# A change to a kernel

A Trainium2 kernel in raw Bass. Each change is traced through the code before it is run; then its result is given, and at the end why.

## The inputs

From the reference program:

~~~python
D_MODEL = 1024
BATCH = 1
SEQ = 256
DEPTH = 2
MEM_LEN = 256
N_EVEN = (DEPTH + 1) // 2
N_ODD = DEPTH // 2
MIX_WIDTH = D_MODEL
A_WIDTH = MIX_WIDTH // 2
A_CONV = 3
B_WIDTH = MIX_WIDTH - A_WIDTH
POOL_WINDOWS = (2, 4, 8, 16)
B_GROUP = B_WIDTH // len(POOL_WINDOWS)
IN_COLS = 3 * A_WIDTH + B_WIDTH
C_CONV = 31
XATTN_HEADS = 4
XATTN_HEAD_DIM = D_MODEL // XATTN_HEADS
D_FF = ((8 * D_MODEL // 3 + 255) // 256) * 256
N_EXPERTS = 8
TOP_K = 2
D_FF_EXPERT = 7 * D_MODEL // 2
EPS = 1e-6
HEAD_DIM = 64
ROPE_DIM = HEAD_DIM // 4
ROPE_THETA = 500000.0
NORM_EPS = 1e-6
NEG_INF = -1e30
FORCE_SCORE = 1e6
MOBA_HEADS = D_MODEL // (2 * HEAD_DIM)
MOBA_BLOCK = 256
MOBA_TOPK = 3
MOBA_QCHUNK = 32
DIFF_HEADS = D_MODEL // (4 * HEAD_DIM)
DIFF_VDIM = 2 * HEAD_DIM
DIFF_QCHUNK = 128
MOBA_W = MOBA_HEADS * HEAD_DIM
DIFF_QK_W = DIFF_HEADS * 2 * HEAD_DIM
DIFF_V_W = DIFF_HEADS * DIFF_VDIM
EVEN_IN = 3 * MOBA_W + 2 * DIFF_QK_W + DIFF_V_W
EVEN_MIX = MOBA_W + DIFF_V_W
def setup_inputs(seed=0):
    out = dict(first_inputs(seed))
    for name, value in second_inputs(seed + 1).items():
        if name != "x":
            out[name + "_2"] = value
    return out
def setup_inputs(seed=0):
    import zlib
    import numpy as np
    out = dict(_drawn_inputs(seed))
    spreads = {}
    factors = {'ev_pool_scale': 3.487,
     'od_ln_g': 2.895,
     'od_ln_b': 3.144,
     'xa_norm': 8.0,
     'xa_norm_mem': 3.671,
     'norm1_g_2': 8.0,
     'norm2_g_2': 4.464,
     'final_g_2': 8.281,
     'ev_lambda_2': 8.0,
     'ev_subln_g_2': 8.0,
     'od_cmp_pos_2': 5.312,
     'od_cmp_b1_2': 52.304,
     'od_cmp_b2_2': 64.0,
     'moe_bg_2': 8.0,
     'moe_be_2': 8.0}
    for name, (base, spread) in spreads.items():
        noise = np.random.default_rng([zlib.crc32(name.encode()), seed]).standard_normal(out[name].shape)
        drawn = base * np.exp(spread * noise) if base else spread * noise
        out[name] = jnp.asarray(drawn.astype(out[name].dtype))
    for name, factor in factors.items():
        out[name] = (out[name] * factor).astype(out[name].dtype)
    return out
~~~

## The kernel

This version passes the check below. Parts that the changes do not touch are left out, as marked.

~~~python
from contextlib import ExitStack
import concourse.bass as bass
import numpy as np
from concourse import mybir
F32 = mybir.dt.float32
I32 = mybir.dt.int32
BF16 = mybir.dt.bfloat16
ALU = mybir.AluOpType
ACT = mybir.ActivationFunctionType
AX = mybir.AxisListType
P = 128
T = 256
TC = T // P
D = 1024
KD = D // P
# ... lines 16 to 23 left out
E2, E2_FF = 16, 256
EG, EPG = 4, 4
HD = 64
MOBA_H, DIFF_H, NSA_H, NSA_KV = 8, 4, 16, 4
# ... lines 28 to 38 left out
def _lay(**parts):
    at = 0
    for name, n in parts.items():
        CONST[name] = (at, n)
        at += n
# ... lines 44 to 50 stand in the diff
HP, QP = P // 2, P // 4
CAPS = [3 * QP if i < PAIRED else HP for i in range(E1)]
# ... lines 53 to 58 left out
GROUP_CAP = 3 * QP
DEAL = 4
GROUP_CAPS = [GROUP_CAP, GROUP_CAP, HP, HP]
GROUP_MOST = [T, T // 2, T // 3, T // 4]
GROUP_MORE = [(g, at, min(P, n - at + 1 & ~1)) for g, (n, cap) in enumerate(zip(GROUP_MOST, GROUP_CAPS)) for at in range(cap, n, P)]
def shape_constants():
    c = np.zeros((P, NCONST), np.float32)
    def put(name, a):
        at, n = CONST[name]
        c[:, at:at + n] = np.asarray(a, np.float32).reshape(P, n)
    p = np.arange(P)
    pos = (np.arange(TC)[None, :] * P + p[:, None])
# ... lines 71 to 76 stand in the diff
    for m in range(P):
        if m % HD < half:
# ... lines 79 to 81 left out
    put("rot", rot)
    for b in range(2):
        put(f"dup{b}", (p[:, None] == p[None, :] % HD + HD * b))
    inv = (np.float32(THETA) ** (-np.arange(0, ROPE, 2, dtype=np.float32) / np.float32(ROPE))).astype(np.float32)
    ang = (np.arange(T, dtype=np.float32)[:, None] * inv[None, :]).astype(np.float32)
# ... lines 87 to 140 left out
        self.b, self.n, self.freed, self.before = b, n, freed, before
# ... lines 142 to 149 left out
def stacked_blocks_kernel(nc, A, consts_dram, counts_dram, slots_dram, out):
    with ExitStack() as ctx:
        def sb(name, shape, dt=F32):
            return ctx.enter_context(nc.sbuf_tensor(name, shape, dt))[:]
# ... lines 154 to 157 left out
        xn = sb("xn", [P, KD, T])
        memT = sb("memT", [P, KD, T])
# ... lines 160 to 167 left out
        ones = sb("ones", [P, P])
        mean_of = sb("mean_of", [P, P])
        roots = sb("roots", [P, 3, 2 * DIFF_H])
# ... lines 171 to 175 left out
        router2 = sb("router2", [P, 2, KD, EG + E2])
        gate_w = sb("gate_w", [P, KD, 3 * NSA_H])
        cmp_w2 = sb("cmp_w2", [P, 2, CMP_F // P, HD])
        rowbias = sb("rowbias", [1, 2, EG + E2])
        b2v = sb("b2v", [1, HD])
        lamrow = sb("lamrow", [1, 4, HD])
        lam = sb("lam", [P, 8])
# ... lines 183 to 188 stand in the diff
        gates = sb("gates", [P, TC, 3 * NSA_H])
        mx = sb("mx", [P, 4, TC])
# ... lines 191 to 219 left out
        PBUF = 4
# ... lines 221 to 263 left out
        x_group = [xn[:, :, i * GROUP_CAP:(i + 1) * GROUP_CAP] for i in range(2)]
        x_group.append(memT.rearrange("p k t -> p (k t)")[:, D + T:].rearrange("p (k n) -> p k n", k=KD))
        x_group.append(zf[:, at_z + 5 * EG:at_z + 5 * EG + KD * GROUP_CAP].rearrange("p (k n) -> p k n", k=KD))
# ... lines 267 to 272 left out
        g_ith = kT[:, 7, 24:24 + EG * EG].rearrange("p (i g) -> p i g", i=EG)
        g_prod = kT[:, 7, 176:176 + TC * EG * EG].rearrange("p (c i g) -> p c i g", c=TC, i=EG)
# ... lines 275 to 280 stand in the diff
        def ada_acc(a):
            home = sq.rearrange("p k t -> p (k t)") if a.in_sq else att
            return home[:, a.i % 2 * WBLK:(a.i % 2 + 1) * WBLK]
        mixed = xn
        PSB = [ctx.enter_context(nc.psum_tensor(f"bank{b}", [P, 512], F32))[:] for b in range(8)]
        def con(name):
            at, n = CONST[name]
            return const[:, at:at + n]
# ... lines 289 to 297 left out
        bank_full = [sem(f"bank_full{b}") for b in range(8)]
        bank_free = [sem(f"bank_free{b}") for b in range(8)]
# ... lines 300 to 317 left out
        root_ready = sem("root_ready")
# ... lines 319 to 350 left out
        xtok_ready = sem("xtok_ready")
        gather_ready = sem("gather_ready")
        gathered = sem("gathered")
# ... lines 354 to 394 left out
        def fill(b, freed=None):
# ... lines 396 to 403 left out
        def fill_turn(freed=None):
            turn_at[0] = (turn_at[0] + 1) % 4
            return fill(turn_at[0], freed)
# ... lines 407 to 435 left out
        def col_load(W, at, n=WBLK, to=0):
            src = W[:, at:at + n].rearrange("(k p) n -> p k n", p=P)
            return lambda b: (kblk(b)[:, :, to:to + n], src)
        def row_load(W, at, n=WBLK, to=0):
# ... lines 440 to 467 left out
        def linear(W, c0, n, done, beside=None, starts=None):
# ... lines 469 to 480 left out
        def token_linear(W, c0, n, done, beside=None):
# ... lines 482 to 493 left out
        def root_of(st, freed, bank=None):
# ... lines 495 to 499 left out
        def norm(h_at, to_xn=True, shifted=False, freed=None, bank=None):
            st = Stage()
            st.h, st.raw = h_at, None
            st.sq = count(sq_ready, 4)
            st.xn = count(xn_ready, KD) if to_xn else None
            st.scaled = count(scaled_ready, KD) if shifted else None
            if freed is None:
                freed = (scaled_ready, st.scaled + KD) if shifted else (xn_ready, st.xn + KD)
            root_of(st, freed, bank)
            sum_of(st)
            return st
# ... lines 511 to 515 left out
        def column_norm(h_at, raw, bank=None):
            st = Stage()
            st.h, st.sq, st.xn, st.scaled = h_at, count(sq_ready, 4), None, None
            root_of(st, (var_ready, counted(var_ready) + 1), bank)
            st.sum, st.added = count(sum_ready, 1), 0
            st.raw, st.raws = raw, count(raw_ready, 4)
            return st
        def raw_units(st, units, banks):
            st.raw_units = [(b, u, [f, fill(bank, f.freed)]) for (b, u, f), bank in zip(units, banks)]
            b, u, fills = st.raw_units[-1]
# ... lines 526 to 693 left out
        def cross(l, h_at, kv, beside, beside_out=None):
# ... lines 695 to 747 left out
        route1.fill = fill_turn()
        route1.n, route1.comb = count(route_ready, 1), counted(comb_ready)
        route1.step, route1.turn = count(route_step, 2), count(logits_copied, 1)
# ... lines 751 to 774 left out
        def four_fills(sem):
            return [fill_turn((sem, count(sem, 1) + 1)) for _ in range(4)]
# ... lines 777 to 809 left out
        twin.sq, twin.xn, twin.scaled = count(sq_ready, 4), count(xn_ready, KD), count(scaled_ready, KD)
        twin.spread = count(spread_ready, 1)
        root_of(twin, (evened, counted(evened) + 2))
        twin.again = fill_turn((h_ready, twin.h + 4))
        count(h_ready, 4)
# ... lines 815 to 821 stand in the diff
            st.xtok = four_fills(xtok_ready)
            r.xtok = counted(xtok_ready)
            r.sort_fill = fill_turn()
            r.slots, r.sort, r.most = count(slots_landed, 16), count(sort_ready, 1), count(most_ready, 1)
            r.take = count(gather_ready, 2)
            st.groups, st.steps, st.blocks_begin = [], [], len(blocks)
            st.sg, st.before, st.paired, st.width = counted(sg_ready), [], False, GROUP_CAP
            st.gather = four_fills(gathered) + four_fills(gathered)
            r.weights_fill, r.weights = fill_turn((weights_ready, count(weights_ready, 1) + 1)), counted(weights_ready)
            r.comb = counted(comb_ready)
            r.pos_fills = [fill_turn((comb_ready, count(comb_ready, 1) + 1)) for _ in range(EG // 2)]
# ... lines 833 to 903 left out
        def rope_linear(W, c0, n, raw=None):
# ... lines 905 to 955 left out
        od2.norm = norm(moe2[0].h, shifted=True, freed=(evened, counted(evened) + 2))
# ... lines 957 to 977 left out
        for st in od2.kv:
# ... lines 979 to 998 left out
        for i, st in enumerate(od2.cmp):
# ... lines 1000 to 1019 left out
        for i, st in enumerate(od2.cmp):
# ... lines 1021 to 1066 left out
        def _(sp):
# ... lines 1068 to 1113 left out
            for st in moe2:
# ... lines 1115 to 1128 left out
                with sp.If(sp.value_load(most2[0:1, st.l:st.l + 1], min_val=0, max_val=T) > GROUP_CAP):
                    for b in blocks[at - SLOTS:at]:
                        released(b)
                    for m, (g, at_slot, w) in enumerate(GROUP_MORE):
                        of = sp.value_load(order2[0:1, st.l * EG + g:st.l * EG + g + 1], min_val=0, max_val=EG - 1)
# ... lines 1134 to 1162 left out
        def _(pe):
            def open_bank(f):
                if f.before is not None:
                    pe.wait_ge(*f.before.freed)
                return PSB[f.b]
# ... lines 1168 to 1181 left out
            def shifted_unit(st, i, ready=None, middle=None):
                b, u, fills = st.raw_units[i]
# ... lines 1184 to 1196 left out
            def raws(st):
                return lambda k: pe.wait_ge(raw_ready, st.raws + k // 2 + 1)
# ... lines 1199 to 1232 left out
            def normed(st):
                return lambda k: pe.wait_ge(xn_ready, st.xn + k + 1)
# ... lines 1235 to 1252 left out
            def pe_mean_squares(st, n=10):
                if n:
                    busy(st.idle, n)
                pe.wait_ge(sum_ready, st.sum + 1)
                ps = open_bank(st.fill)
                for c in range(TC):
                    for j in range(2):
                        mm = nc.tensor.matmul(ps[:, c:c + 1], sq[:, j, c * P:(c + 1) * P], mean_of[:, 0:1],
                                              start=j == 0, stop=j == 1)
                mm.then_inc(bank_full[st.fill.b], 1)
# ... lines 1263 to 1268 left out
            def pe_norm(st, n=10):
                pe_mean_squares(st, n)
                pe_roots(st)
                busy(st.idle, 4 if st.scaled is not None else 2)
# ... lines 1273 to 1390 left out
            def pe_memory_kv(st, of=None):
                def ready(k):
# ... lines 1393 to 1413 left out
            def gate_up(x, of=None):
                landed(x.gate)
                landed(x.up)
                for j, f in enumerate(x.units):
                    ps = open_bank(f)
                    src = xn if of is None or j >= 2 else of.raw
                    ready = None if of is None else {0: raws(of), 2: normed(of)}.get(j)
# ... lines 1421 to 1657 left out
            def scatter_slots(st, ready):
                for f in st.y:
                    pe.wait_ge(*f.freed)
                pe.wait_ge(scatter_ready, ready)
# ... lines 1662 to 1681 left out
            def ada_sums(adas):
                for a in adas:
                    pe.wait_ge(ada_ready, a.n + 1)
                    ps = open_bank(a.fill)
# ... lines 1686 to 1698 stand in the diff
                for c in range(TC):
                    mm = nc.tensor.transpose(PSB[st.fill.b][:, T + c * n:T + (c + 1) * n], logit_rows[0:n, c * P:(c + 1) * P],
                                             ident[0:n, 0:n])
                mm.then_inc(logits_turned, 1)
            def pe_spread(fills, x):
                for u, f in enumerate(fills):
# ... lines 1705 to 1710 left out
            def tokens_by_row(fills, route, n, x=xn):
                for i, f in enumerate(fills):
                    if i == 1:
                        turn_logits(route, n)
                    ps = open_bank(f)
                    for k in range(4):
                        mm = nc.tensor.transpose(ps[:, k * P:(k + 1) * P],
                                                 x[:, i % 2 * 4 + k, i // 2 * P:(i // 2 + 1) * P], ident)
                    mm.then_inc(bank_full[f.b], 1)
            def count_tokens(st, chosen, n):
# ... lines 1721 to 1723 left out
                for i, parts in enumerate(([(earlier, 0)], [(ones[:], 0), (earlier, 1)], [(ones[:], 0), (ones[:], 1)])):
                    for m, (w, c) in enumerate(parts):
                        mm = nc.tensor.matmul(ps[:, i * n:(i + 1) * n], w, chosen[:, c, :],
# ... lines 1727 to 1736 stand in the diff
                pe.wait_ge(gather_ready, r.take + 1)
                for k, f in enumerate(st.gather):
                    ps = open_bank(f)
                    for c in range(TC):
                        mm = nc.tensor.matmul(ps[:, 0:EG * GROUP_CAP].rearrange("p (g n) -> p g n", g=EG),
                                              xn_tok[:, c, k * P:(k + 1) * P], g_take[:, :, c, 0:GROUP_CAP],
# ... lines 1743 to 1783 left out
            def pe_excess(st):
                l = st.l
                done, copied, made = excess_product[l], excess_copied[l], excess_made[l]
                pe.wait_ge(most_ready, st.route.most + 1)
# ... lines 1788 to 1953 left out
            pe.wait_ge(xtok_ready, 4)
# ... lines 1955 to 1998 left out
            def twin_spread():
                pe.wait_ge(root_ready, twin.root + 1)
# ... lines 2001 to 2004 left out
            shifted_unit(twin, 0, raws(twin), twin_means)
            twin_turn()
            shifted_unit(twin, 1, None, twin_spread)
            pe_linear(r[1], xn, normed(twin))
            rotate(r[0], 0)
            pe_linear(r[2], xn, None)
# ... lines 2011 to 2016 stand in the diff
            rotate(r[2], 8)
            scores, rest = pe_maps(ev2.att)
# ... lines 2019 to 2036 left out
            pe.wait_ge(root_ready, ev2.heads.root + 1)
# ... lines 2038 to 2095 left out
                        mm = nc.tensor.matmul(ps[:, at:at + QP], part_hid[:, i, o, fc * P:(fc + 1) * P], con("fold"),
                                              start=True, stop=True)
# ... lines 2098 to 2156 left out
        def _(act):
            def full(f):
                act.wait_ge(bank_full[f.b], f.n)
                return PSB[f.b]
# ... lines 2161 to 2165 left out
            def root(st, n=TC):
                act.wait_ge(var_ready, st.var + 1)
                nc.scalar.activation(roots[:, 1, 0:n], roots[:, 0, 0:n], ACT.Sqrt).then_inc(std_ready, 1)
            def shift_rows(st, shift):
                for k in range(KD):
                    act.wait_ge(scaled_ready, st.scaled + k + 1)
                    nc.scalar.activation(xn[:, k, :], xn[:, k, :], ACT.Identity, bias=shift(k)).then_inc(xn_ready, 1)
            def copy_unit(st, dst, i, scale=None, of=None):
                b, u, f = st.units[i]
                d = dst(i)
                if of is not None and i < 2:
                    act.wait_ge(evened, of.even + i + 1)
# ... lines 2178 to 2180 left out
                if scale is None:
                    nc.scalar.copy(d, ps).then_inc(f.freed[0], 1)
                else:
                    nc.scalar.activation(d, ps, ACT.Copy, scale=scale).then_inc(f.freed[0], 1)
            def copy_shifted(st, to, scale=1.0):
                for i, (b, u, fills) in enumerate(st.raw_units):
                    act.wait_ge(evened, st.even + i + 1)
                    for c, f in enumerate(fills):
                        ins = nc.scalar.activation(to[:, 2 * i + c, :], full(f)[:, 0:T], ACT.Identity, scale=scale,
                                                   bias=shift_out[:, i, c:c + 1])
                    ins.then_inc(fills[0].freed[0], 1)
# ... lines 2192 to 2198 left out
            def act_attention(st, q_unit):
                def exps(j):
                    act.wait_ge(score_ready, st.score + j.i + 1)
                    p = p_att[:, j.i % PBUF]
                    for c in range(TC):
                        ins = nc.scalar.activation(p[:, c, 0:j.W], p[:, c, 0:j.W], ACT.Exp,
                                                   bias=mx[:, j.i % PBUF, c:c + 1], accum_out=den[:, j.i % PBUF, c:c + 1])
# ... lines 2206 to 2213 left out
                def output(j):
                    if j.last:
# ... lines 2216 to 2220 left out
                        nc.scalar.copy(dst, ps).then_inc(mix_ready, 1)
# ... lines 2222 to 2235 left out
            def act_maps(st):
                units = st.units
                def exps(u):
                    for half, f in enumerate(u.late_fill):
                        act.wait_ge(score_ready, st.score + 3 * u.i + half + 1)
                        for s in range(2):
                            at = 4 + 2 * half + s
                            ins = nc.scalar.activation(u.late[half][:, s, :], PSB[f.b][:, s * T:(s + 1) * T], ACT.Exp,
                                                       bias=u.less[:, at:at + 1], accum_out=u.mass[:, at:at + 1])
# ... lines 2245 to 2247 left out
                def turned(u):
                    for r, f in enumerate(u.turn):
                        nc.scalar.copy(u.pT[:, r * 2 * T:(r + 1) * 2 * T], full(f)).then_inc(probT_ready, 1)
                def output(u):
# ... lines 2252 to 2255 left out
                    nc.scalar.copy(dst, ps).then_inc(mix_ready, 1)
# ... lines 2257 to 2278 left out
            def act_gates(units, first=0, last=None, w=T, of=None):
                for i in range(first, len(units) if last is None else last):
                    if of is not None and i < 2:
                        act.wait_ge(evened, of.even + i + 1)
# ... lines 2283 to 2286 left out
            def act_turned(st, x, paired=None):
# ... lines 2288 to 2292 left out
                nc.scalar.copy(hid[:, x.c % 2, :, 0:w], ps[:, 0:HC * at].rearrange("p (j t) -> p j t", j=HC)[:, :, 0:w])\
                    .then_inc(bank_free[x.turn.b], 1)
# ... lines 2295 to 2302 left out
            def copy_places(st, w):
                nc.scalar.copy(scatter[0:w, :], full(st.place)[0:w, 0:T]).then_inc(scatter_ready, 1)
            def act_doubles(st):
                for d, x in enumerate(st.doubles):
# ... lines 2307 to 2314 left out
                    else:
# ... lines 2316 to 2318 left out
                        if x.up_part is not None:
                            act.wait_ge(*x.two.tile[2])
                            act.wait_ge(*x.two.tile[3])
                            nc.scalar.copy(y_upper, PSB[x.two.fill.b][HP:P, :]).then_inc(up_parted, 1)
# ... lines 2323 to 2327 left out
            def copy_triple_y(st):
                y0, y1 = st.y
                full(y0)
                nc.scalar.copy(y_slot[0:3 * QP, 0:512], PSB[y0.b][0:3 * QP, :])
                nc.scalar.copy(y_slot[HP:3 * QP, 512:D], PSB[y0.b][3 * QP:P, :]).then_inc(y_ready, 1)
                nc.scalar.copy(y_upper, full(y1)[HP:P, :]).then_inc(y_halved, 1)
            def act_gathered(st):
                for i, f in enumerate(st.gather):
                    nc.scalar.copy(xn[:, 2 * i:2 * i + 2, 0:st.width],
                                   full(f).rearrange("p (c t) -> p c t", c=2)[:, :, 0:st.width]).then_inc(gathered, 1)
            def act_spread(fills):
# ... lines 2339 to 2354 stand in the diff
            def act_route(st, *parts):
                act.wait_ge(route_step, st.step + 1)
# ... lines 2357 to 2359 left out
            def copy_group_y(x):
                if x.paired:
                    nc.scalar.copy(y_slot[:, 0:512], full(x.y[0])).then_inc(y_ready, 1)
                else:
                    copy_triple_y(x)
# ... lines 2365 to 2380 stand in the diff
                    c0, c1 = x.c
                    if prev is not None:
# ... lines 2383 to 2408 left out
            def act_excess(st):
                l = st.l
                done, copied, made = excess_product[l], excess_copied[l], excess_made[l]
                act.wait_ge(most_ready, st.route.most + 1)
# ... lines 2413 to 2421 stand in the diff
                            nc.scalar.activation(gate_lower[0][0:w, :], PSB[0][0:w, :], ACT.Silu).then_inc(copied, 1)
                            act.wait_ge(done, 9 * m + 4 + 3 * n)
                            nc.scalar.copy(hid[:, 0, :, 0:w], PSB[2].rearrange("p (j t) -> p j t", j=HC)[:, :, 0:w])\
                                .then_inc(copied, 1)
                        act.wait_ge(done, 9 * m + 8)
                        for half in range(2):
                            ins = nc.scalar.copy(y_slot[0:w, half * 512:(half + 1) * 512], PSB[4 + half][0:w, :])
# ... lines 2429 to 2468 left out
            for i in range(4):
# ... lines 2470 to 2475 left out
                for c in range(2):
                    nc.scalar.activation(sg[:, c, :], PSB[f.b][:, c * T:(c + 1) * T], ACT.Sigmoid,
                                         bias=col("od_pw1_b", KD + 2 * i + c)).then_inc(sg_ready, 1)
# ... lines 2479 to 2496 left out
            for st in moe1:
# ... lines 2498 to 2502 left out
                if st.paired:
                    nc.scalar.copy(y_slot[:, 0:512], full(st.y[0])).then_inc(y_ready, 1)
# ... lines 2505 to 2508 left out
            with act.If(act.value_load(order[0:1, E1:E1 + 1], min_val=0, max_val=T) > CAPS[0]):
                for m, (rank, at, w) in enumerate(MORE):
# ... lines 2511 to 2515 left out
                    nc.scalar.copy(scatter[0:w, :], PSB[6][0:w, 0:T]).then_inc(more_placed, 1)
# ... lines 2517 to 2521 left out
                    for half in range(2):
                        act.wait_ge(more_full, m * PER + 4 + HC * N1 + half + 1)
                        nc.scalar.copy(y_slot[0:w, half * 512:(half + 1) * 512], PSB[4 + half][0:w, :]).then_inc(more_y, 1)
# ... lines 2525 to 2527 left out
            nc.scalar.copy(rstd[0:2, :], PSB[twin.fill.b][0:2, T:2 * T]).then_inc(twin_copied, 1)
# ... lines 2529 to 2531 left out
            nc.scalar.activation(lam[0:1, 4:6], lam[0:1, 2:4], ACT.Exp).then_inc(lam_step, 1)
# ... lines 2533 to 2554 left out
            for i, st in enumerate(od2.kv):
# ... lines 2556 to 2558 left out
                for b, c, f in st.vu:
                    nc.scalar.copy(vtok[:, c, i * KW:(i + 1) * KW], full(f)[:, 0:KW]).then_inc(proj_ready, 1)
# ... lines 2561 to 2568 left out
            for i, st in enumerate(od2.cmp):
                for o, f in enumerate(st.pfills):
                    nc.scalar.copy(part_hid[:, i, o, :], full(f)[:, 0:CMP_F]).then_inc(cmp_ready, 1)
            for i, st in enumerate(od2.cmp):
                ps = full(st.hfill)
                for fc in range(CMP_F // P):
                    src, bias = ps[:, 2 * fc * QP:2 * (fc + 1) * QP], col("od_cmp_b1_2", 2 * i + fc)
# ... lines 2576 to 2584 left out
            for i, st in enumerate(od2.cmp):
                ps = full(st.ofill)
                if i == 0:
                    for hb in range(2):
                        half = slice(hb * HD, (hb + 1) * HD)
                        nc.scalar.activation(kcmp[half, :, :, hb, :].rearrange("p c o n -> p o c n"),
                                             ps[half, 0:2 * QP].rearrange("p (o c n) -> p o c n", o=2, c=2),
                                             ACT.Identity, bias=col("cmp_b2k", 0)[half]).then_inc(cmp_ready, 1)
                else:
                    for e in range(2):
                        nc.scalar.activation(vcmp[:, :, e, :], ps[:, 0:2 * HD].rearrange("p (c d) -> p c d", c=2),
                                             ACT.Identity, scale=con("rowhalf")[:, e:e + 1]).then_inc(cmp_ready, 1)
            flat_cmp = p_cmp.rearrange("p c h n -> p (c h n)")
            nc.scalar.copy(flat_cmp, full(od2.by_block)).then_inc(blockwise_ready, 1)
# ... lines 2599 to 2603 left out
            def turned_compressed():
                nc.scalar.copy(pT_cmp.rearrange("p h t -> p (h t)"), full(od2.att.second)).then_inc(csoft_ready, 1)
# ... lines 2606 to 2609 left out
            act.wait_ge(root_ready, final2.root + 1)
            for half in range(2):
                nc.scalar.activation(x_tok[:, 0, half * 512:(half + 1) * 512], full(out_fills[2 * half]), ACT.Copy,
                                     scale=roots[:, 1, 0:1]).then_inc(rows_out[0], 1)
# ... lines 2614 to 2617 left out
        def _(dve):
            steps = [0]
            def step(ins):
                steps[0] += 1
                ins.then_inc(vector_step, 1)
                return steps[0]
            def after(n):
                dve.wait_ge(vector_step, n)
            def chain(ins):
                after(step(ins))
            def full(f):
                dve.wait_ge(bank_full[f.b], f.n)
                return PSB[f.b]
# ... lines 2631 to 2634 left out
            def inv_root(st, n=TC, scale=1.0):
                nc.vector.tensor_scalar(roots[:, 0, 0:n], full(st.fill)[:, 0:n], scale, EPS, ALU.mult, ALU.add)\
                    .then_inc(var_ready, 1)
                mend_root(st, n)
            def mend_root(st, n):
# ... lines 2640 to 2644 left out
                nc.vector.scalar_tensor_tensor(y, a, 1.5, y, ALU.add, ALU.mult).then_inc(root_ready, 1)
# ... lines 2646 to 2689 left out
            def normalise_raw(st, first):
                add_squares(st)
                root = root_rows(st)
                chain(nc.vector.tensor_copy(rstd, root))
                even(first)
                dve.wait_ge(raw_ready, st.raws + 4)
                for u in range(4):
                    at = slice(2 * u, 2 * u + 2)
                    nc.vector.tensor_tensor(xn[:, at, :], st.raw[:, at, :], twice(root), ALU.mult).then_inc(xn_ready, 2)
                dve.wait_ge(xn_ready, st.xn + KD)
            def normalise(st, g, shifted=False, given=None, rooted=False, then=None):
                if rooted:
                    dve.wait_ge(spread_ready, st.spread + 1)
                    root = PSB[st.fill.b][:, T:2 * T]
                else:
                    add_squares(st)
                    root = root_rows(st)
                if given is not None:
                    dve.wait_ge(*given)
                dve.wait_ge(h_ready, st.h)
                for k in range(KD):
                    nc.vector.scalar_tensor_tensor(xn[:, k, :], h[:, k, :], g(k), root, ALU.mult, ALU.mult)\
                        .then_inc(scaled_ready if shifted else xn_ready, 1)
                if then is not None:
                    then(root)
                dve.wait_ge(xn_ready, st.xn + KD)
# ... lines 2716 to 2744 left out
            def dve_attention(st, beside):
                def scores(j):
# ... lines 2747 to 2754 left out
                    ins.then_inc(bank_free[j.s_fill.b], 1)
# ... lines 2756 to 2838 left out
            def gated(st, s):
                x, w = st.steps[s], st.width
                if s >= 2:
                    dve.wait_ge(*st.steps[s - 2].used)
                elif st.before is not None:
                    dve.wait_ge(*st.before)
                for j, f in enumerate(x.units):
# ... lines 2846 to 2848 left out
                    nc.vector.tensor_tensor(hj, sg[:, (x.at + j) % 2, 0:w], ps[:, T:T + w], ALU.mult)\
                        .then_inc(bank_free[f.b], 1)
# ... lines 2851 to 2872 left out
            def triple_first(st, x, weights=None):
# ... lines 2874 to 2876 left out
                tile_product(to[HP:3 * QP, :], c0, x.one, slice(3 * QP, P), 3, weights=weights)\
                    .then_inc(bank_free[x.one.fill.b], 1)
# ... lines 2879 to 2889 left out
            def triple_third(st, x, weights=None):
# ... lines 2891 to 2893 left out
                tile_product(to[HP:3 * QP, :], c1, x.three, slice(QP, HP), 1, weights=weights)\
                    .then_inc(bank_free[x.two.fill.b], 1)
# ... lines 2896 to 2918 left out
            def ada_columns(adas):
                for a in adas:
# ... lines 2921 to 2923 left out
                    nc.vector.tensor_reduce(to, full(a.fill).rearrange("p (j n) -> p j n", n=P), AX.X, ALU.add)\
                        .then_inc(bank_free[a.fill.b], 1)
# ... lines 2926 to 2967 left out
            def dve_route1(st, of):
# ... lines 2969 to 2971 left out
                dve.wait_ge(root_ready, of.root + 1)
                nc.vector.tensor_tensor(v, PSB[f.b][:, T:T + TC * E1].rearrange("p (c n) -> p c n", c=TC),
                                        roots[:, 1, 0:TC].unsqueeze(2).to_broadcast([P, TC, E1]), ALU.mult)\
                    .then_inc(bank_free[f.b], 1)
# ... lines 2976 to 2980 left out
                dve.wait_ge(route_step, st.step + 2)
# ... lines 2982 to 2984 left out
                nc.vector.tensor_copy(kT[:, 7, 0:(TC + 1) * E1], full(f)[:, 0:(TC + 1) * E1]).then_inc(bank_free[f.b], 1)
# ... lines 2986 to 2988 left out
                take_slots(0, CAPS[0], of=first_slot).then_inc(gather_ready, 1)
# ... lines 2990 to 3000 left out
                for src, dst in ((slot_of, slot), (comb[:, :, 0:E1], weight)):
                    for c in range(TC):
                        chain(nc.vector.tensor_tensor(prod, is_ith, src[:, c, :].unsqueeze(1).to_broadcast([P, E1, E1]),
# ... lines 3004 to 3007 left out
                chain(nc.vector.tensor_tensor(prod, is_ith, n_tokens.unsqueeze(1).to_broadcast([P, E1, E1]), ALU.mult))
                chain(nc.vector.tensor_reduce(load_of, prod, AX.X, ALU.add))
# ... lines 3010 to 3022 stand in the diff
                v = flat(5, TC * EG, EPG)
                mg, me = mred[:, 0:TC], mred[:, TC:TC + TC * EG]
                pick(gl, EG, TC, rg, con("before4"))
                nc.vector.tensor_scalar(chosen, rg, 1.0, None, ALU.is_lt).then_inc(route_ready, 1)
                chain(nc.vector.tensor_copy(flat(5, TC, E2), el))
# ... lines 3028 to 3032 left out
                nc.vector.tensor_copy(kT[:, 7, 0:(TC + 1) * EG], full(f)[:, 0:(TC + 1) * EG]).then_inc(bank_free[f.b], 1)
# ... lines 3034 to 3045 left out
                nc.vector.tensor_copy(order2[0:1, layer * EG:(layer + 1) * EG], g_order[0:1]).then_inc(order_ready, 1)
# ... lines 3047 to 3058 left out
                takes(0, GROUP_CAP).then_inc(gather_ready, 1)
# ... lines 3060 to 3062 left out
                dve.wait_ge(route_step, st.step + 2)
                chain(nc.vector.tensor_reduce(mg, eg, AX.X, ALU.add))
                chain(nc.vector.reciprocal(mg, mg))
                chain(nc.vector.tensor_tensor(rg, chosen, mg.unsqueeze(2).to_broadcast([P, TC, EG]), ALU.mult))
                chain(top2(ee, re_, EPG, TC * EG, me, ee))
                gw = flat(2, TC * EG, 1).to_broadcast([P, TC * EG, EPG])
# ... lines 3069 to 3071 left out
                chain(nc.vector.tensor_tensor(ranked, g_ith, g_tokens.unsqueeze(1).to_broadcast(square), ALU.mult))
                chain(nc.vector.tensor_reduce(g_load, ranked, AX.X, ALU.add))
                chain(nc.vector.tensor_scalar(g_load[:, EG - 1:], g_load[:, EG - 1:], float(GROUP_CAP - GROUP_CAPS[-1]), None, ALU.add))
                chain(nc.vector.tensor_reduce(g_most[0:1], g_load[0:1], AX.X, ALU.max))
# ... lines 3076 to 3083 stand in the diff
                dve.wait_ge(weights_ready, r.weights)
                def place_group(x):
# ... lines 3086 to 3088 left out
                def add_group(x):
                    dve.wait_ge(h_ready, x.h)
                    add_chunks(x.out, lambda k: mod[:, l, 5, k:k + 1], ALU.mult)
# ... lines 3092 to 3129 left out
            def dve_excess(st):
                l = st.l
                done, copied, made = excess_product[l], excess_copied[l], excess_made[l]
                dve.wait_ge(most_ready, st.route.most + 1)
# ... lines 3134 to 3161 left out
            def rotary(st, at_chunk, tmp=rot_tmp):
                for i, f in enumerate(st.rots):
                    x = z[:, at_chunk + 2 * i:at_chunk + 2 * i + 2, :]
                    nc.vector.tensor_tensor(tmp, full(f).rearrange("p (c t) -> p c t", c=2), twice(con("sin")),
                                            ALU.mult).then_inc(bank_free[f.b], 1)
# ... lines 3167 to 3220 left out
            root = PSB[norm_mem.fill.b][:, T:2 * T]
            for u in range(4):
                mp = memT[:, 2 * u:2 * u + 2, :]
                nc.vector.tensor_tensor(mp, mp, twice(root), ALU.mult).then_inc(mem_scaled, 1)
# ... lines 3225 to 3297 left out
            root = root_rows(conv)
            for k in range(KD):
                nc.vector.scalar_tensor_tensor(conv_y[:, k, :], conv_y[:, k, :], col("od_ln_g", k), root,
# ... lines 3301 to 3303 left out
            add_squares(norm_moe)
            inv_root(norm_moe)
# ... lines 3306 to 3311 stand in the diff
            chain(nc.vector.scalar_tensor_tensor(twin_mean[:, :, 1], g, 1.0 / D, g, ALU.mult, ALU.mult))
            for st in moe1:
# ... lines 3314 to 3356 left out
            nc.vector.tensor_reduce(lam[0:1, 2:4], prod, AX.X, ALU.add).then_inc(lam_step, 1)
            dve.wait_ge(lam_step, 2)
            for i in range(2):
                last = step(nc.vector.tensor_tensor(lam[0:1, 6 + i:7 + i], lam[0:1, 5:6], lam[0:1, 4:5], ALU.subtract))
            after(last)
            nc.vector.tensor_scalar(lam[0:1, 6:8], lam[0:1, 6:8], -LAMBDA0, None, ALU.add).then_inc(lam_ready, 1)
            ev2_tmp = att[:, 8 * T:10 * T].rearrange("p (c t) -> p c t", c=2)
# ... lines 3364 to 3370 stand in the diff
            scores(ev2.att.units[0])
            probs(ev2.att.units[0])
# ... lines 3373 to 3378 left out
            inv_root(ev2.heads, 2 * DIFF_H, D / P)
# ... lines 3380 to 3407 left out
                last = step(nc.vector.tensor_scalar(g0, g0, con("cmprow")[:, c:c + 1], None, ALU.mult))
# ... lines 3409 to 3440 left out
            dve.wait_ge(root_ready, final2.root + 1)
            for half in range(2):
                nc.vector.tensor_scalar(x_tok[:, 1, half * 512:(half + 1) * 512], full(out_fills[2 * half + 1]),
                                        roots[:, 1, 1:2], None, ALU.mult).then_inc(rows_out[1], 1)
# ... lines 3445 to 3470 left out
~~~

## The check

Each version is built for the chip and then run in the instruction-level simulator with its race detector on. The run must end, and the outputs must be finite and agree with the reference within bounds. A version can fail by a data race, a semaphore race, a deadlock, NaN or inf, wrong values, a read of memory that it has not written, or a refusal by the build. The simulator fills memory that was never written with NaN and refuses most reads of bytes that still belong to an earlier tile.

## Change 1, to the kernel above

~~~diff
--- before.py
+++ after.py
@@ -44,7 +44,7 @@
     return at
 NCMP_PAD = 16
 NCONST = _lay(ident=P, causal=P, rot=P, dup0=P, dup1=P, cos=T, sin=T, cmpmask=TC * NCMP_PAD,
-              cmprow=TC, before8=64, before4=16, fold=P // 4, rowhalf=2)
+              cmprow=TC, before8=64, before4=16, fold=P // 4, rowhalf=2, quads=P // 4, of_quad=4)
 TOP = 2
 MOST = [T] + [min(T, TOP * T // i) for i in range(1, E1)]
 PAIRED = 5
@@ -71,6 +71,8 @@
     put("ident", np.eye(P))
     put("causal", np.where(p[None, :] <= p[:, None], 0.0, NEG))
     put("fold", p[:, None] % (P // 4) == np.arange(P // 4)[None, :])
+    put("quads", p[:, None] // DEAL == np.arange(P // 4)[None, :])
+    put("of_quad", p[:, None] % DEAL == np.arange(DEAL)[None, :])
     put("rowhalf", p[:, None] // NCMP_PAD % 2 == np.arange(2)[None, :])
     rot = np.zeros((P, P))
     half = ROPE // 2
@@ -183,6 +185,7 @@
         cs = sb("cs", [P, KD])
         mod = sb("mod", [P, 2, 6, KD])
         scol = sb("scol", [P, 2, 2, KD])
+        shift_dealt = sb("shift_dealt", [P, 2, KD])
         logit = sb("logit", [P, TC, EG + E2])
         rt = sb("rt", [P, 6, TC, 16])
         comb = sb("comb", [P, TC, E2])
@@ -275,6 +278,7 @@
         g_order, g_load = kT[:, 7, 232:232 + EG], kT[:, 7, 236:236 + EG]
         comb_by = kT[:, 7, 224:224 + TC * EPG].rearrange("p (c n) -> p c n", c=TC)
         order_f = kT[:, 7, 128:128 + E1 + 1]
+        shift_parts = rt[:, 4:6].rearrange("p i c n -> p (i c n)").rearrange("p (b l k r) -> p b l k r", b=4, l=2, r=DEAL)
         raw_shifted = att[:, 0:KD * (T + 2)].rearrange("p (k t) -> p k t", k=KD)
         def flat(i, g, n):
             return rt[:, i].rearrange("p c n -> p (c n)")[:, 0:g * n].rearrange("p (g n) -> p g n", g=g)
@@ -815,7 +819,8 @@
         def experts(l, h_at):
             st = Stage()
             st.l = l
-            st.norm = norm(h_at, shifted=True)
+            st.norm = column_norm(h_at, memT)
+            st.norm.g = lambda k: scol[:, l, 1, k:k + 1]
             st.route = r = Stage()
             r.fill = fill_turn()
             r.n, r.step, r.turn = count(route_ready, 1), count(route_step, 2), count(logits_copied, 1)
@@ -1686,13 +1691,11 @@
                     for j in range(WBLK // P):
                         mm = nc.tensor.transpose(ps[:, j * P:(j + 1) * P], ada_acc(a)[:, j * P:(j + 1) * P], ident)
                     mm.then_inc(bank_full[a.fill.b], 1)
-            def pe_route(st, W, n, ready, bias=None, x=xn):
-                ps = open_bank(st.fill)[0:n, 0:T]
+            def pe_route(st, W, n, ready, x, opened=False):
+                ps = (PSB[st.fill.b] if opened else open_bank(st.fill))[0:n, 0:T]
                 for k in range(KD):
                     ready(k)
-                    mm = nc.tensor.matmul(ps, W[:, k, :], x[:, k, :], start=k == 0, stop=bias is None and k == KD - 1)
-                if bias is not None:
-                    mm = nc.tensor.matmul(ps, bias, ones[0:1, :].unsqueeze(1).to_broadcast([1, TC, P]), start=False, stop=True)
+                    mm = nc.tensor.matmul(ps, W[:, k, :], x[:, k, :], start=k == 0, stop=k == KD - 1)
                 mm.then_inc(bank_full[st.fill.b], 1)
             def turn_logits(st, n):
                 pe.wait_ge(logits_copied, st.turn + 1)
@@ -1727,10 +1730,16 @@
                                               start=m == 0, stop=m == len(parts) - 1)
                 mm.then_inc(bank_full[st.sort_fill.b], 1)
             def pe_experts(st):
-                pe_norm(st.norm)
                 r = st.route
-                pe_route(r, router2[:, st.l], EG + E2, normed(st.norm), rowbias[:, st.l, :])
-                tokens_by_row(st.xtok, r, EG + E2)
+                n = EG + E2
+                ps = open_bank(r.fill)[:, T + TC * n:T + (TC + 1) * n]
+                for k in range(KD):
+                    nc.tensor.matmul(ps, mod[:, st.l, 3, k:k + 1].to_broadcast([P, P]), router2[:, st.l, k, :],
+                                     start=k == 0, stop=False)
+                nc.tensor.matmul(ps, ones[0:1, :], rowbias[:, st.l, :], start=False, stop=True)
+                pe_route(r, router2[:, st.l], n, raws(st.norm), x=memT, opened=True)
+                pe_mean_squares(st.norm, 0)
+                tokens_by_row(st.xtok, r, n, memT)
                 count_tokens(r, flat(4, TC, EG), EG)
                 busy(st.norm.idle, 7)
                 pe.wait_ge(xtok_ready, r.xtok)
@@ -2011,6 +2020,9 @@
             rotate(r[1], 4)
             pe.wait_ge(lam_ready, 1)
             ps = open_bank(ev2.lam_fill)
+            for b in range(4):
+                nc.tensor.matmul(ps[b * QP:(b + 1) * QP, 8:8 + 2 * KD], con("quads"),
+                                 shift_parts[:, b].rearrange("p l k r -> p (l k r)"), start=True, stop=True)
             nc.tensor.matmul(ps[:, 0:2], ones[0:1, :], lam[0:1, 6:8], start=True, stop=True)\
                 .then_inc(bank_full[ev2.lam_fill.b], 1)
             pe_linear(r[3], xn, None)
@@ -2339,16 +2351,16 @@
                 for u, f in enumerate(fills):
                     nc.scalar.copy(z[:, 2 * u:2 * u + 2, :], full(f).rearrange("p (c t) -> p c t", c=2))\
                         .then_inc(comb_ready, 1)
-            def act_tokens_by_row(fills, of=None):
+            def act_tokens_by_row(fills, of, deal=False):
                 for i, f in enumerate(fills):
                     to = xn_tok[:, i // 2, i % 2 * 512:(i % 2 + 1) * 512]
-                    if of is None:
+                    act.wait_ge(root_ready, of.root + 1)
+                    if deal:
                         dealt_to = xn_tok[:, i // 2, :].rearrange("q (k r p) -> q k p r", r=DEAL, p=P)
                         features = [slice(0, KD // DEAL // 2), slice(KD // DEAL // 2, KD // DEAL)][i % 2]
-                        nc.scalar.copy(dealt_to[:, features], full(f).rearrange("q (k p r) -> q k p r", r=DEAL, p=P))\
-                            .then_inc(xtok_ready, 1)
+                        nc.scalar.activation(dealt_to[:, features], full(f).rearrange("q (k p r) -> q k p r", r=DEAL, p=P),
+                                             ACT.Copy, scale=roots[:, 1, i // 2:i // 2 + 1]).then_inc(xtok_ready, 1)
                     else:
-                        act.wait_ge(root_ready, of.root + 1)
                         nc.scalar.activation(to, full(f), ACT.Copy, scale=roots[:, 1, i // 2:i // 2 + 1]).then_inc(xtok_ready, 1)
             def copy_logits(st, n):
                 nc.scalar.copy(logit_rows[0:n, :], full(st.fill)[0:n, 0:T]).then_inc(logits_copied, 1)
@@ -2365,16 +2377,17 @@
             def act_experts(st):
                 squares(st.norm, h)
                 act.dma_start(slot_const, slots_dram).then_inc(slots_landed, 16)
+                copy_logits(st.route, EG + E2)
                 root(st.norm)
-                shift_rows(st.norm, lambda k: mod[:, st.l, 3, k:k + 1])
-                copy_logits(st.route, EG + E2)
-                act_tokens_by_row(st.xtok)
+                act_tokens_by_row(st.xtok, st.norm, True)
                 act_route(st.route, flat(0, TC, EG), flat(1, TC * EG, EPG))
                 for k, f in enumerate(st.gather):
                     ps = full(f)
-                    nc.scalar.copy(xn[:, k, 0:2 * GROUP_CAP], ps[:, 0:2 * GROUP_CAP])
-                    nc.scalar.copy(x_group[2][:, k, :], ps[:, 2 * GROUP_CAP:3 * GROUP_CAP])
-                    nc.scalar.copy(x_group[3][:, k, :], ps[:, 3 * GROUP_CAP:4 * GROUP_CAP]).then_inc(gathered, 1)
+                    shift = shift_dealt[:, st.l, k:k + 1]
+                    nc.scalar.activation(xn[:, k, 0:2 * GROUP_CAP], ps[:, 0:2 * GROUP_CAP], ACT.Identity, bias=shift)
+                    nc.scalar.activation(x_group[2][:, k, :], ps[:, 2 * GROUP_CAP:3 * GROUP_CAP], ACT.Identity, bias=shift)
+                    nc.scalar.activation(x_group[3][:, k, :], ps[:, 3 * GROUP_CAP:4 * GROUP_CAP], ACT.Identity, bias=shift)\
+                        .then_inc(gathered, 1)
                 act_spread(st.route.pos_fills)
                 prev = None
                 for x in st.groups:
@@ -2413,9 +2426,9 @@
                 with act.If(act.value_load(most2[0:1, l:l + 1], min_val=0, max_val=T) > GROUP_CAP):
                     for m, (g, at, w) in enumerate(GROUP_MORE):
                         act.wait_ge(done, 9 * m + 1)
-                        for i in range(4):
-                            ins = nc.scalar.copy(xn[:, 2 * i:2 * i + 2, 0:w],
-                                                 PSB[i].rearrange("p (c t) -> p c t", c=2)[:, :, 0:w])
+                        for k in range(KD):
+                            ins = nc.scalar.activation(xn[:, k, 0:w], PSB[k // 2][:, k % 2 * T:k % 2 * T + w], ACT.Identity,
+                                                       bias=shift_dealt[:, l, k:k + 1])
                         ins.then_inc(copied, 1)
                         for n in range(2):
                             act.wait_ge(done, 9 * m + 3 + 3 * n)
@@ -3010,13 +3023,18 @@
                 chain(nc.vector.tensor_scalar(load_of[:, PAIRED:], load_of[:, PAIRED:], float(CAPS[0] - CAPS[-1]), None, ALU.add))
                 chain(nc.vector.tensor_reduce(order_f[:, E1:], load_of, AX.X, ALU.max))
                 nc.vector.tensor_copy(order[0:1, E1:], order_f[0:1, E1:]).then_inc(excess_ready, 1)
-            def dve_route2(st, layer):
+            def dve_route2(st, layer, of):
                 f = st.fill
                 n = EG + E2
                 dve.wait_ge(logits_turned, st.turn + 1)
                 src = PSB[f.b][:, T:T + TC * n].rearrange("p (c n) -> p c n", c=TC)
                 gl, el = logit[:, :, 0:EG], logit[:, :, EG:n]
-                nc.vector.tensor_copy(logit[:], src).then_inc(bank_free[f.b], 1)
+                dve.wait_ge(root_ready, of.root + 1)
+                of_shift = PSB[f.b][:, T + TC * n:T + (TC + 1) * n]
+                for c in range(TC):
+                    ins = nc.vector.scalar_tensor_tensor(logit[:, c, :], src[:, c, :], roots[:, 1, c:c + 1], of_shift,
+                                                         ALU.mult, ALU.add)
+                ins.then_inc(bank_free[f.b], 1)
                 freed(f)
                 eg, ee = flat(0, TC, EG), flat(1, TC * EG, EPG)
                 rg, re_, chosen = flat(2, TC, EG), flat(3, TC * EG, EPG), flat(4, TC, EG)
@@ -3076,8 +3094,8 @@
                 nc.vector.tensor_copy(most2[0:1, layer:layer + 1], g_most[0:1]).then_inc(most_ready, 1)
             def dve_experts(st):
                 l, r = st.l, st.route
-                normalise(st.norm, lambda k: scol[:, l, 1, k:k + 1], shifted=True)
-                dve_route2(r, l)
+                inv_root(st.norm)
+                dve_route2(r, l, st.norm)
                 f = r.weights_fill
                 nc.vector.tensor_copy(place_weight, full(f)[:, 0:4 * EG].rearrange("p (g i e) -> p g i e", g=EG, i=2))\
                     .then_inc(weights_ready, 1)
@@ -3306,6 +3324,12 @@
             dve_route1(route1, norm_moe)
             ada_scales(0)
             ada_scales(1)
+            for l in range(2):
+                for k in range(KD // DEAL):
+                    step(nc.vector.tensor_tensor(shift_parts[:, :, l, k, :],
+                                                 mod[:, l, 3, k * DEAL:(k + 1) * DEAL].unsqueeze(2).to_broadcast([P, 4, DEAL]),
+                                                 con("of_quad").unsqueeze(1).to_broadcast([P, 4, DEAL]), ALU.mult))
+            after(steps[0])
             g = col("final_norm", 0, KD)
             chain(nc.vector.tensor_tensor(twin_scale, scol[:, 0, 0, :], g, ALU.mult))
             chain(nc.vector.tensor_scalar(twin_mean[:, :, 0], g, 0.0, 1.0 / D, ALU.mult, ALU.add))
@@ -3364,7 +3388,8 @@
             rotary(ev2.ropes[0], 0, ev2_tmp)
             rotary(ev2.ropes[1], 4, ev2_tmp)
             f = ev2.lam_fill
-            nc.vector.tensor_copy(lam[:, 0:2], full(f)[:, 0:2]).then_inc(bank_free[f.b], 1)
+            nc.vector.tensor_copy(shift_dealt.rearrange("p l k -> p (l k)"), full(f)[:, 8:8 + 2 * KD])
+            nc.vector.tensor_copy(lam[:, 0:2], PSB[f.b][:, 0:2]).then_inc(bank_free[f.b], 1)
             freed(f)
             rotary(ev2.ropes[2], 8, ev2_tmp)
             scores, probs, rest = dve_maps(ev2.att)
~~~

### Trace

1. The hunks in order.
- Constants: `quads` (32 columns) and `of_quad` (4 columns) are added, with their `put` lines.
- New SBUF `shift_dealt` [128,2,8], 64 bytes a partition. New view `shift_parts` over `rt[:, 4:6]`.
- `experts`: `norm(..., shifted=True)` becomes `column_norm(h_at, memT)`, plus a `g`.
- `pe_route`: no bias, new `opened`. `pe_experts`: 8 + 1 shift matmuls into columns 296:316 of `r.fill`, logits from `memT`, then `pe_mean_squares(st.norm, 0)`.
- Lam bank: four matmuls into columns 8:24.
- ACT: token rows scaled by `roots`; `copy_logits` before `root`; gathers and excess copies take a bias.
- `dve_route2`: `root_ready` wait and `scalar_tensor_tensor`. `dve_experts`: `normalise` becomes `inv_root`.
- DVE: four products fill `shift_parts`; one copy fills `shift_dealt`.

2. Does `shift_parts` have a legal shape? `rt[:, 4:6]` is 2\*2\*16 = 64 elements. With b=4, l=2, r=4 that leaves k=2, which equals `KD // DEAL`. Each product is [128,4,4]. For l=0,k=0 it reads `mod[:, 0, 3, 0:4]`; for l=1,k=1 it reads `mod[:, 1, 3, 4:8]`. All 64 elements are written by the four trips.

3. Is the dealt order right? For block b, output row 32b+q, column (l,k,r) sums p with p//4 = q and p%4 = r, giving the shift of chunk 4k+b, row 4q+r. Its feature is 128(4k+b)+4q+r = 512k+4(32b+q)+r. The token rows put feature 512k+4p+r at chunk 4k+r, partition p, by `"q (k p r) -> q k p r"`. At b=0,q=0 the feature is 512k+r; at b=3,q=31 it is 512k+508+r. Both agree with p=0 and p=127.

4. Do the lam-bank matmuls disturb one another? Each writes one quadrant (`b * QP`, 32 rows), columns 8:24, from a [128,32] stationary and a 16-column moving operand. The final `ps[:, 0:2]` with `start=True` clears written-bits over the bank; the Trainium skill's PSUM page says the bits are cleared, not the data. The earlier groups are finished, so columns 8:24 stay.

5. Are the operands of those matmuls ordered? PE waits `pe.wait_ge(lam_ready, 1)`. DVE raises it after `after(steps[0])` in its own order, so the products are complete. `shift_dealt` is copied before the increment of `bank_free[f.b]`, which sits on the next DVE instruction, followed by `freed(f)`. Other users of `rt` between the write and the read lie in lines left out.

6. Is the shift row of the logits sound? n=20, so columns 296:316 fit in 512, and the turned logits use 256:296. The group opens at k=0 with `stop=False` and closes at the `ones` matmul. `pe_route` then starts a new group in columns 0:256 of quadrant 0; it clears bits there but keeps the finished data. `opened=True` avoids a second wait on the bank.

7. What does the new DVE logits instruction read? `src` is `PSB[f.b][:, 256:296]` and `of_shift` is `PSB[f.b][:, 296:316]`, both tensor inputs from PSUM; only `roots` is SBUF. The Trainium skill's PSUM page allows one tensor input from PSUM and says the second is read as zeros without an error. On the chip the router shift and `rowbias` would vanish from the logits. This is a fault, either silent wrong values or a refusal; the page does not say that the build refuses it.

8. Does the new order of bank openings stall? `norm.fill` is taken before `r.fill`, yet PE opens `r.fill` first. If the norm also takes its bank from the turn, they are neighbours in a four-bank rotation. The third `xtok` fill would need `var_ready` of the norm, and the fourth the `bank_free` of `dve_route2`. `turn_logits` runs at i=1, ahead of both. The inversion alone forms no cycle, provided the norm's mean square is produced.

9. Who produces it? `pe_mean_squares` begins with `pe.wait_ge(sum_ready, st.sum + 1)`. `column_norm` reserves that increment: `count(sum_ready, 1), 0`. In the old version DVE entered `normalise(st.norm, ...)`, which, not rooted, ran `add_squares(st)`. Now `dve_experts` starts with `inv_root(st.norm)`.

10. Does `inv_root` do the sum itself? Its printed body reads `full(st.fill)[:, 0:n]`, increments `var_ready` and calls `mend_root`. `full` waits for `bank_full` of the norm's bank, which only `pe_mean_squares` fills. There is no sum there. The passing code writes the pair explicitly for `norm_moe`, whose root `dve_route1` uses in the same way: `add_squares(norm_moe)` then `inv_root(norm_moe)`. `normalise_raw` also opens with `add_squares(st)`.

11. Could ACT or an earlier caller do it? `squares(st.norm, h)` stays on ACT. The bodies of `squares` and `add_squares` are left out, but `add_squares` is the DVE step kept separately after it in the passing code. No hunk adds another call for this norm.

12. The wait chain at layer 0 of `moe2`: PE finishes `pe_route`, then stands at `sum_ready >= st.sum + 1`. DVE stands in `inv_root` for `bank_full` of `norm.fill`. ACT passes `copy_logits`, then stands in `root` for `var_ready`, which comes from `inv_root`. None can move. `dve_route2`, with the PSUM pair of step 7, lies after this point.

13. Remaining ACT changes. Excess: k=0 reads `PSB[0]` columns 0:w, k=3 reads `PSB[1]` from 256, k=7 reads `PSB[3]` from 256; this matches the old c,t split. Gather: each of the three pieces in a fill uses the same per-partition bias, one `gathered` increment at the end, as before. `memT` is reused by `x_group[2]` only after `full(f)` of a gather, which PE issues behind its token transposes.

14. Weighing: the missing sum stops every schedule at the first second-stage experts, before the double PSUM read executes. The double PSUM read would come first only if the build rejects it, which no quoted rule establishes. The forecast is a hang at `sum_ready`, with a build refusal as the main alternative.

Verdict before the run: it deadlocks (chance of passing: 8 in 100).

### Result

The version was refused by the build.

~~~text
AssertionError: scalar_tensor_tensor: in0 and in1 cannot both be in PSUM; an instruction reads at most one non-scalar input from PSUM (copy one to SBUF first)
  line 2630, in stacked_blocks_kernel: @block_.vector
  line 3411, in _: dve_experts(moe2[0])
  line 3098, in dve_experts: dve_route2(r, l, st.norm)
  line 3035, in dve_route2: ins = nc.vector.scalar_tensor_tensor(logit[:, c, :], src[:, c, :], roots[:, 1, c:c + 1], of_shift,
~~~

## Trying a fix

Step 7 found it: the refused scalar_tensor_tensor at line 3035 has in0 `src[:, c, :]` and in1 `of_shift`, both PSUM. Scaling must land in SBUF before the addition. Steps 9 to 12 also require the missing `add_squares(st.norm)`, restored here.

~~~diff
--- before.py
+++ after.py
@@ -3032,8 +3032,7 @@
                 dve.wait_ge(root_ready, of.root + 1)
                 of_shift = PSB[f.b][:, T + TC * n:T + (TC + 1) * n]
-                for c in range(TC):
-                    ins = nc.vector.scalar_tensor_tensor(logit[:, c, :], src[:, c, :], roots[:, 1, c:c + 1], of_shift,
-                                                         ALU.mult, ALU.add)
-                ins.then_inc(bank_free[f.b], 1)
+                chain(nc.vector.tensor_tensor(logit[:], src, roots[:, 1, 0:TC].unsqueeze(2).to_broadcast([P, TC, n]), ALU.mult))
+                nc.vector.tensor_tensor(logit[:], logit[:], of_shift.unsqueeze(1).to_broadcast([P, TC, n]), ALU.add)\
+                    .then_inc(bank_free[f.b], 1)
                 freed(f)
                 eg, ee = flat(0, TC, EG), flat(1, TC * EG, EPG)
@@ -3095,4 +3094,5 @@
             def dve_experts(st):
                 l, r = st.l, st.route
+                add_squares(st.norm)
                 inv_root(st.norm)
                 dve_route2(r, l, st.norm)
~~~

Each new product or addition reads one tensor from PSUM, and `chain` orders the in-place addition after the product. The last read still raises `bank_free` once, so its count stays. Unless a left-out line already makes it, `add_squares` supplies the `sum_ready` increment that `pe_mean_squares` awaits. No space is added. The remaining risk is a second fault hidden by the refusal, likely around left-out helpers that fill `memT`; that keeps the estimate moderate. Chance of passing: 66 in 100.

The patched version passed the check.

The run confirms that the refused pair is gone and that the patched version ends with right values; it was not run on a chip. The patch cures the fault: one product and one addition, each over both token chunks, replace the fused instruction of each chunk. "Scaling must land in SBUF" is too strong: copying `of_shift` there would also do. "Steps 9 to 12 also require" `add_squares(st.norm)` guesses at left-out lines; no run tested that hunk alone.

## Why change 1 failed

A Vector instruction may take at most one tensor input from PSUM. The rule is that of the build's assertion and of the Trainium skill's PSUM page. Before the change, `rowbias` was added by a matmul inside the logits' own group, and DVE took the sum with `nc.vector.tensor_copy(logit[:], src)`, which has a single tensor input. The second input came in only with the separate shift row.

On a chip. The build refuses this version, so no program exists and nothing reaches a chip.

The trace in hindsight. Step 7 found the pair and left open whether the build refuses it. Step 14 ranked it behind a hang, although a refusal while the instruction is built precedes every wait. Both PSUM operands were printed in one call and the rule was known, so it should have been the verdict.

Steps 9 and 10 read the printed lines correctly: `column_norm` reserves an increment of `sum_ready`, and the printed part of `inv_root` makes no sum. "None can move" in step 12, and the claim in step 14 that the missing sum stops every schedule, did not follow from that. The bodies of `squares` and `add_squares` and the lines that produce the raw columns are left out, and `column_norm` reserving `st.sum, st.added` and `st.raws` together leaves room for the sum to go with the raw columns. The failing version was never simulated, so its refusal does not show whether the hang was real.

To carry over. When a change feeds a matmul result straight into a two-tensor Vector instruction, check the memory of in0 and in1, and rank a broken operand rule ahead of any hang inferred from lines left out.
